# A change to a kernel

A Trainium2 kernel in Tile for eight cores. Each change is traced through the code before it is run; then its result is given, and at the end why.

## The reference

~~~python
import jax, jax.numpy as jnp
from jax import lax
import numpy as np
D_MODEL = 1024
BATCH = 1
SEQ = 1024
DEPTH = 1
POOL_GROUPS = 4
POOL_WINDOWS = (2, 4, 8, 16)
POOL_GROUP_W = 128
POOL_W = POOL_GROUPS * POOL_GROUP_W
POOL_OUT_GROUP_W = D_MODEL // POOL_GROUPS
ATTN_HEADS = 16
HEAD_DIM = 64
ATTN_W = ATTN_HEADS * HEAD_DIM
Q_BLOCK = 128
N_BRANCH = 2
IN_W = POOL_W + 3 * ATTN_W + ATTN_HEADS + N_BRANCH * D_MODEL
PEER_HEADS = 8
N_KEYS = 128
N_EXPERTS = N_KEYS * N_KEYS
PEER_HALF = 128
PEER_KEY_DIM = 2 * PEER_HALF
PEER_TOPK = 16
TOK_CHUNK = 128
N_MOD = 6
EPS = 1e-6
NEG_INF = -1e30
kernel_name = "hybrid_pool_fox_peer_adaln_block"
def rmsnorm(x, g):
    xf = x.astype(jnp.float32)
    y = xf * lax.rsqrt(jnp.mean(xf * xf, axis=-1, keepdims=True) + EPS)
    return (y * g.astype(jnp.float32)).astype(x.dtype)
def modulate(h, shift, scale):
    return h * (1.0 + scale[:, None, :]) + shift[:, None, :]
def causal_pool_mixer(u, w_pool, pool_scale):
    B, S, _ = u.shape
    ug = u.reshape(B, S, POOL_GROUPS, POOL_GROUP_W)
    cs = jnp.cumsum(ug.astype(jnp.float32), axis=1)
    pos = jnp.arange(S)
    means = []
    for g, w in enumerate(POOL_WINDOWS):
        csg = cs[:, :, g]
        lag = jnp.pad(csg, ((0, 0), (w, 0), (0, 0)))[:, :S]
        cnt = jnp.minimum(pos + 1, w).astype(jnp.float32)[None, :, None]
        means.append((csg - lag) / cnt)
    pooled = jnp.stack(means, axis=2).astype(u.dtype) - ug
    y = jnp.einsum('bsgc,gcd->bsgd', pooled, w_pool).reshape(B, S, D_MODEL)
    return y * pool_scale
def forgetting_attention(q, k, v, log_f):
    B, S, H, Dh = q.shape
    F = jnp.transpose(jnp.cumsum(log_f.astype(jnp.float32), axis=1), (0, 2, 1))
    scale = Dh ** -0.5
    outs = []
    for i in range(S // Q_BLOCK):
        q0 = i * Q_BLOCK
        L = q0 + Q_BLOCK
        s = jnp.einsum('bqhd,bkhd->bhqk', q[:, q0:L], k[:, :L],
                       preferred_element_type=jnp.float32) * scale
        s = s + F[:, :, q0:L, None] - F[:, :, None, :L]
        qpos = q0 + jnp.arange(Q_BLOCK)
        kpos = jnp.arange(L)
        s = jnp.where(kpos[None, :] <= qpos[:, None], s, NEG_INF)
        p = jax.nn.softmax(s, axis=-1).astype(v.dtype)
        outs.append(jnp.einsum('bhqk,bkhd->bqhd', p, v[:, :L]))
    return jnp.concatenate(outs, axis=1).reshape(B, S, H * Dh)
def peer_ffn(h, w_query, sub_keys, expert_u, expert_v):
    B, S, D = h.shape
    q = jnp.einsum('bsd,dk->bsk', h, w_query).reshape(B, S, PEER_HEADS, 2, PEER_HALF)
    sc = jnp.einsum('bshpc,hpnc->bshpn', q, sub_keys,
                    preferred_element_type=jnp.float32)
    s1, i1 = lax.top_k(sc[..., 0, :], PEER_TOPK)
    s2, i2 = lax.top_k(sc[..., 1, :], PEER_TOPK)
    cand_s = (s1[..., :, None] + s2[..., None, :]).reshape(B, S, PEER_HEADS, PEER_TOPK * PEER_TOPK)
    cand_i = (i1[..., :, None] * N_KEYS + i2[..., None, :]).reshape(B, S, PEER_HEADS, PEER_TOPK * PEER_TOPK)
    top_s, sel = lax.top_k(cand_s, PEER_TOPK)
    idx = jnp.take_along_axis(cand_i, sel, axis=-1)
    gates = jax.nn.softmax(top_s, axis=-1).astype(h.dtype)
    T = B * S
    n_chunks = T // TOK_CHUNK
    hc = h.reshape(n_chunks, TOK_CHUNK, D)
    ic = idx.reshape(n_chunks, TOK_CHUNK, PEER_HEADS, PEER_TOPK)
    gc = gates.reshape(n_chunks, TOK_CHUNK, PEER_HEADS, PEER_TOPK)
    def chunk(args):
        xc, ec, wc = args
        u = expert_u[ec]
        a = jax.nn.gelu(jnp.einsum('cd,chkd->chk', xc, u), approximate=False) * wc
        return jnp.einsum('chk,chkd->cd', a, expert_v[ec])
    out = lax.map(chunk, (hc, ic, gc))
    return out.reshape(B, S, D)
def setup_float32(seed: int = 0) -> dict:
    key = jax.random.key(0)
    ks = jax.random.split(key, 20)
    nrm = jax.random.normal
    d = D_MODEL
    x = nrm(ks[0], (BATCH, SEQ, d), jnp.float32)
    c = nrm(ks[1], (BATCH, d), jnp.float32)
    w_mod = nrm(ks[2], (DEPTH, d, N_MOD * d), jnp.float32) * (0.5 * d ** -0.5)
    b_mod = nrm(ks[3], (DEPTH, N_MOD * d), jnp.float32) * 0.02
    norm1_g = 1.0 + 0.02 * nrm(ks[4], (DEPTH, d), jnp.float32)
    w_in = nrm(ks[5], (DEPTH, d, IN_W), jnp.float32) * d ** -0.5
    b_f = jax.random.uniform(ks[6], (DEPTH, ATTN_HEADS), jnp.float32, 1.0, 4.0)
    w_pool = nrm(ks[7], (DEPTH, POOL_GROUPS, POOL_GROUP_W, POOL_OUT_GROUP_W), jnp.float32) * POOL_GROUP_W ** -0.5
    pool_scale = 1.0 + 0.02 * nrm(ks[8], (DEPTH, d), jnp.float32)
    w_out = nrm(ks[9], (DEPTH, d, d), jnp.float32) * d ** -0.5
    norm2_g = 1.0 + 0.02 * nrm(ks[10], (DEPTH, d), jnp.float32)
    peer_w_query = nrm(ks[11], (DEPTH, d, PEER_HEADS * PEER_KEY_DIM), jnp.float32) * d ** -0.5
    peer_sub_keys = nrm(ks[12], (DEPTH, PEER_HEADS, 2, N_KEYS, PEER_HALF), jnp.float32) * PEER_HALF ** -0.5
    peer_u = nrm(ks[13], (DEPTH, N_EXPERTS, d), jnp.float32) * d ** -0.5
    peer_v = nrm(ks[14], (DEPTH, N_EXPERTS, d), jnp.float32) * PEER_HEADS ** -0.5
    final_g = 1.0 + 0.02 * nrm(ks[15], (d,), jnp.float32)
    return {"x": x, "c": c, "w_mod": w_mod, "b_mod": b_mod, "norm1_g": norm1_g,
            "w_in": w_in, "b_f": b_f, "w_pool": w_pool, "pool_scale": pool_scale,
            "w_out": w_out, "norm2_g": norm2_g, "peer_w_query": peer_w_query,
            "peer_sub_keys": peer_sub_keys, "peer_u": peer_u, "peer_v": peer_v,
            "final_g": final_g}
def reference_float32(x, c, w_mod, b_mod, norm1_g, w_in, b_f, w_pool, pool_scale, w_out,
              norm2_g, peer_w_query, peer_sub_keys, peer_u, peer_v, final_g):
    B, S, D = x.shape
    for l in range(DEPTH):
        mod = jnp.einsum('bd,de->be', c, w_mod[l]) + b_mod[l]
        sh1, sc1, gt1, sh2, sc2, gt2 = jnp.split(mod, N_MOD, axis=-1)
        h = modulate(rmsnorm(x, norm1_g[l]), sh1, sc1)
        z = jnp.einsum('bsd,de->bse', h, w_in[l])
        o = 0
        u_pool = z[..., o:o + POOL_W]; o += POOL_W
        q = z[..., o:o + ATTN_W].reshape(B, S, ATTN_HEADS, HEAD_DIM); o += ATTN_W
        k = z[..., o:o + ATTN_W].reshape(B, S, ATTN_HEADS, HEAD_DIM); o += ATTN_W
        v = z[..., o:o + ATTN_W].reshape(B, S, ATTN_HEADS, HEAD_DIM); o += ATTN_W
        f_logit = z[..., o:o + ATTN_HEADS]; o += ATTN_HEADS
        g_a = jax.nn.sigmoid(z[..., o:o + D]); o += D
        g_b = jax.nn.sigmoid(z[..., o:o + D])
        y_a = causal_pool_mixer(u_pool, w_pool[l], pool_scale[l])
        log_f = jax.nn.log_sigmoid((f_logit + b_f[l]).astype(jnp.float32))
        y_b = forgetting_attention(q, k, v, log_f)
        y = g_a * y_a + g_b * y_b
        x = x + gt1[:, None, :] * jnp.einsum('bsd,de->bse', y, w_out[l])
        h2 = modulate(rmsnorm(x, norm2_g[l]), sh2, sc2)
        x = x + gt2[:, None, :] * peer_ffn(h2, peer_w_query[l], peer_sub_keys[l], peer_u[l], peer_v[l])
    return rmsnorm(x, final_g)
_drawn_inputs = setup_float32
def setup_float32(seed=0):
    import zlib
    import numpy as np
    out = dict(_drawn_inputs(seed))
    spreads = {}
    factors = {'norm1_g': 5.014, 'pool_scale': 19.243, 'norm2_g': 31.448, 'final_g': 7.76}
    for name, (base, spread) in spreads.items():
        noise = np.random.default_rng([zlib.crc32(name.encode()), seed]).standard_normal(out[name].shape)
        drawn = base * np.exp(spread * noise) if base else spread * noise
        out[name] = __import__('jax').numpy.asarray(drawn.astype(out[name].dtype))
    for name, factor in factors.items():
        out[name] = (out[name] * factor).astype(out[name].dtype)
    return out
def setup_inputs():
    return {k: jnp.asarray(v).astype(jnp.bfloat16) for k, v in setup_float32(0).items()}
def reference(**inputs):
    out = reference_float32(**{k: v.astype(jnp.float32) for k, v in inputs.items()})
    return jax.tree.map(lambda v: v.astype(jnp.bfloat16), out)
~~~

## The kernel

This version passes the check below. Parts that the changes do not touch are left out, as marked.

~~~python
import numpy as np
import ml_dtypes
import concourse.bass as bass
from concourse import mybir
from concourse.kernels.custom_comms import mesh
ALL = ("core_a", "core_b", "hbm")
G = [list(range(8))]
F32 = mybir.dt.float32
BF = mybir.dt.bfloat16
U32 = mybir.dt.uint32
AF = mybir.ActivationFunctionType
OP = mybir.AluOpType
AX = mybir.AxisListType
K = 1024
def input_shard_spec():
    return {
        "w_mod": (None, ALL, None),
        "c": (None, ALL),
        "b_f": (None, ALL),
        "w_pool": (None, ("core_a", "core_b"), None, "hbm"),
        "pool_scale": (None, ALL),
        "peer_u": (None, ALL, None),
        "peer_v": (None, ALL, None),
    }
def _tables():
    bf = ml_dtypes.bfloat16
    ident = np.eye(128, dtype=np.float32).astype(bf)
    tri = np.where(np.arange(128)[None, :] <= np.arange(128)[:, None], 0.0, -1e30).astype(bf)
    iota = np.broadcast_to(np.arange(128, dtype=np.float32), (128, 128)).astype(bf)
    ones = np.ones((128, 128), dtype=bf)
    triu = (np.arange(128)[:, None] <= np.arange(128)[None, :]).astype(np.float32).astype(bf)
    cst = np.concatenate([ident, tri, iota, ones, triu], axis=1)
    fsel = np.zeros((128, 1), dtype=np.float32)
    fsel[32] = fsel[96] = -1.0
    band = np.zeros((8, 128, 4, 128), dtype=bf)
    a, b = np.arange(128)[:, None], np.arange(128)[None, :]
    for c in range(8):
# ... lines 38 to 43 left out
        band[c, :, 3] = (first - band[c, :, 2].astype(np.float32)).astype(bf)
    return cst, fsel, band
def kernel(tc, ins, outs):
    nc = tc.nc
    V, S, P, T, SY = nc.vector, nc.scalar, nc.gpsimd, nc.tensor, nc.sync
    cst_np, fsel_np, band_np = _tables()
    cst_d = nc.inline_tensor(cst_np, name="cst_tab")
    fsel_d = nc.inline_tensor(fsel_np, name="fsel_tab")
    band_d = nc.inline_tensor(band_np, name="band_tab")
    with tc.sbuf_pool(name="arena", bufs=1) as pool, tc.psum_pool(name="ps", bufs=1) as psp:
        def at(off_k, shape, dt, name, bufs=1):
            return pool.tile(shape, dt, name=name, tag=name, offset=int(off_k * K), bufs=bufs)
        misc = [192 * K]
        def keep(shape, dt, name):
            n = int(np.prod(shape[1:])) * mybir.dt.size(dt)
            o = misc[0]
            misc[0] += (n + 31) // 32 * 32
            return pool.tile(shape, dt, name=name, tag=name, offset=o, bufs=1)
        def psa(shape, dt, name):
            return psp.tile(shape, dt, name=name, tag="a", bufs=4)
        def psb(shape, dt, name):
            return psp.tile(shape, dt, name=name, tag="b", bufs=2)
# ... lines 66 to 68 left out
        cT = keep([128, 1], BF, "cT")
        cst = keep([128, 640], BF, "cst")
        ident, tri, iota = cst[:, 0:128], cst[:, 128:256], cst[:, 256:384]
        ones, triu = cst[:, 384:512], cst[:, 512:640]
        S.dma_start(out=ident, in_=cst_d[:, 0:128])
        wm = at(48, [128, 2048], BF, "wm")
        wm2 = at(20, [128, 4096], BF, "wm2")
        SY.dma_start(out=wm[:], in_=ins["w_mod"][0, :, 0:2048])
        SY.dma_start(out=cT[:], in_=ins["c"][0, :].rearrange("(p k) -> p k", p=128))
        wi = ins["w_in"][0].rearrange("(k p) e -> p k e", p=128)
        wz, wn = {}, {}
        wn["v"] = at(112, [128, 8, 130], BF, "wnv")
        wz["v"] = at(99.75, [128, 8, 130], BF, "wzv")
        for n, nm in enumerate(("q", "k", "u", "ga", "gb")):
            wn[nm] = at(114.25 + 2 * n, [128, 8, 128], BF, "wn" + nm)
            wz[nm] = at(102 + 2 * n, [128, 8, 128], BF, "wz" + nm)
        xa = at(0, [128, 8, 1024], BF, "xa")
        xsrc = ins["x"][0].rearrange("(i p) d -> p i d", p=128)
        def xload(*ii):
            for i in ii:
                SY.dma_start(out=xa[:, i, :], in_=xsrc[:, i, :])
        xload(0, 1, 2, 3)
        SY.dma_start(out=wn["v"][:, :, 0:128], in_=wi[:, :, bass.ds(pid * 128 + 2560, 128)])
        SY.dma_start(out=wn["v"][:, :, 128:130], in_=wi[:, :, bass.ds(pid * 2 + 3584, 2)])
        vraw = at(62, [73, 128], BF, "vraw")
        for o, nm, n in ((0, "norm1_g", 8), (8, "norm2_g", 8), (24, "pool_scale", 1), (25, "b_mod", 48)):
            S.dma_start(out=vraw[o:o + n, :], in_=ins[nm][0].rearrange("(k p) -> k p", p=128))
        S.dma_start(out=vraw[16:24, :], in_=ins["final_g"].rearrange("(k p) -> k p", p=128))
        S.dma_start(out=cst[:, 128:640], in_=cst_d[:, 128:640])
        bfT = keep([128, 2], BF, "bfT")
        S.dma_start(out=bfT[:], in_=ins["b_f"][0:1, :].broadcast_to([128, 2]))
        E = mybir.EngineType
        ms = tc.manual_schedule(engines={E.PE, E.Activation, E.DVE, E.Pool})
        ms.__enter__()
        warm = keep([128, 1], F32, "warm")
        S.activation(out=warm[:], in_=epsT[:], func=AF.Sqrt)
        qz = [at(124.5, [128, 1024], BF, "qz0"), at(126.5, [128, 1024], BF, "qz1")]
        kz = [at(128.5, [128, 1024], BF, "kz0"), at(130.5, [128, 1024], BF, "kz1")]
        vz = [at(132.5, [128, 8, 128], BF, "vz0"), at(134.5, [128, 8, 128], BF, "vz1")]
        lz = at(162.25, [128, 2, 2, 8, 128], BF, "lz")
        ut = at(136.5, [128, 2, 8, 128], BF, "ut")
        wzero = at(188, [128, 512], BF, "wzero")
        V.memset(wzero[:], 0.0)
        wps = psb([128, 512], F32, "wps")
        for _ in range(8):
            T.matmul(wps[:], lhsT=wzero[:, 0:128], rhs=wzero[:], start=True, stop=True)
        P.memset(vz[0][:, :, 64:128], 0.0)
        P.memset(vz[1][:, :, 0:64], 0.0)
        P.memset(lz[:], 0.0)
        V.memset(qz[0][64:128], 0.0)
        V.memset(qz[1][0:64], 0.0)
        V.memset(qz[0][64:65], 1.0)
        V.memset(qz[0][96:97], 1.0)
        V.memset(qz[1][0:1], 1.0)
        V.memset(qz[1][32:33], 1.0)
        def modpart(w, n, nm):
            mps = psa([128, n], F32, "mps" + nm)
            for e in range(n):
                T.matmul(mps[:, e:e + 1], lhsT=w[:, e * 128:(e + 1) * 128], rhs=cT[:], start=True, stop=True)
            msend = keep([128, n], F32, "msend" + nm)
            msi = V.tensor_copy(out=msend[:], in_=mps[:])
            every = at(145 + int(nm), [128, 8, n], F32, "mev" + nm)
            mesh.tile_mesh_allgather_device(tc, every[:], msend[:], "R p f -> S p R f", replica_groups=G)
            return msi, every
        mod = keep([128, 48], F32, "mod")
        vecs = keep([128, 73], F32, "vecs")
        def modsum(every, e0, n):
            m = mod[:, e0:e0 + n]
            V.tensor_reduce(out=m, in_=every[:].rearrange("p r f -> p f r"), axis=AX.X, op=OP.add)
            V.tensor_tensor(out=m, in0=m, in1=vecs[:, 25 + e0:25 + e0 + n], op=OP.add)
        msi, every1 = modpart(wm, 16, "1")
        sh1, sc1, gt1 = mod[:, 0:8], mod[:, 8:16], mod[:, 16:24]
        sh2, sc2, gt2 = mod[:, 24:32], mod[:, 32:40], mod[:, 40:48]
        fsel = keep([128, 1], F32, "fsel")
        band = at(145, [128, 4, 128], BF, "band")
        wpool = keep([128, 128], BF, "wpool")
        xt = at(60, [128, 1024], BF, "xt")
        skr = at(56, [128, 16, 128], BF, "skr")
        urs = [pool.tile([128, 1024], BF, name="ur", tag="ur", offset=64 * K, bufs=8) for j in range(8)]
        def wload(nm, base):
            SY.dma_start(out=wn[nm][:], in_=wi[:, :, bass.ds(base, 128)])
        with tc.issue_after(msi.ins):
            wload("q", pid * 128 + 512)
            wload("k", pid * 128 + 1536)
            xload(4, 5, 6, 7)
            wload("u", (pid // 2) * 128)
            SY.dma_start(out=wm2[:], in_=ins["w_mod"][0, :, 2048:6144])
            SY.dma_start(out=fsel[:], in_=fsel_d[:, :])
            SY.dma_start(out=band[:], in_=band_d[bass.ds(pid, 1), :, :, :].rearrange("o p n f -> (o p) n f"))
            wload("ga", pid * 128 + 3600)
            wload("gb", pid * 128 + 4624)
            SY.dma_start(out=wpool[:], in_=ins["w_pool"][0, 0])
            SY.dma_start(out=xt[:], in_=ins["x"][0, bass.ds(pid * 128, 128), :])
            SY.dma_start(out=skr[:], in_=ins["peer_sub_keys"][0].rearrange("h s n c -> n (h s) c"))
            for j in range(8):
                SY.dma_start(out=urs[j][:], in_=ins["peer_u"][0, j * 128:(j + 1) * 128, :])
        ss = keep([128, 8], F32, "ss")
        rs_ = keep([128, 8], F32, "rs_")
        rsb = keep([128, 2, 8], BF, "rsb")
        rB = at(28, [128, 1024], F32, "rB")
        hA = at(32, [128, 8, 1024], BF, "hA")
        def xtr(i, e):
            t = psa([128, 8, 128], BF, "xps")
            for k in range(8):
                T.transpose(t[:, k, :], xa[:, i, k * 128:(k + 1) * 128], ident)
            (S.copy if e == "S" else V.tensor_copy)(out=hA[:, :, i * 128:(i + 1) * 128], in_=t[:])
        def jkt():
            return at(184, [128, 1024], BF, "jk", bufs=2)
        def gram(i):
            t = psa([128, 128], F32, "gram")
            for k in range(8):
                h = hA[:, k, i * 128:(i + 1) * 128]
                T.matmul(t[:], lhsT=h, rhs=h, start=(k == 0), stop=(k == 7))
            V.scalar_tensor_tensor(out=jkt()[:, 0:128], in0=t[:], scalar=1.0, in1=ident, op0=OP.mult, op1=OP.mult,
                                   accum_out=ss[:, i:i + 1])
        def square(i, e):
            if e == "S":
                S.activation(out=jkt()[:], in_=xa[:, i, :], func=AF.Square, accum_out=ss[:, i:i + 1])
            else:
                V.scalar_tensor_tensor(out=jkt()[:], in0=xa[:, i, :], scalar=1.0, in1=xa[:, i, :], op0=OP.mult,
                                       op1=OP.mult, accum_out=ss[:, i:i + 1])
        def rstd(hf):
            hs = slice(4 * hf, 4 * hf + 4)
            S.activation(out=rs_[:, hs], in_=ss[:, hs], func=AF.Sqrt, bias=epsT[:], scale=1.0 / 1024)
            V.reciprocal(out=rs_[:, hs], in_=rs_[:, hs])
            V.tensor_copy(out=rsb[:, 0, hs], in_=rs_[:, hs])
            V.tensor_tensor(out=rsb[:, 1, hs], in0=rs_[:, hs], in1=rsb[:, 0, hs], op=OP.subtract)
        def rbc(hf):
            t = psa([128, 512], F32, "rbp")
            for i in range(4):
                for s_ in range(2):
                    T.matmul(t[:, i * 128:(i + 1) * 128],
                             lhsT=rsb[:, s_, 4 * hf + i:4 * hf + i + 1].broadcast_to([128, 128]), rhs=ident,
                             start=(s_ == 0), stop=(s_ == 1))
            S.copy(out=rB[:, hf * 512:(hf + 1) * 512], in_=t[:])
        xtr(0, "V")
        vps = psa([128, 74], BF, "vps")
        T.transpose(vps[:, 0:73], vraw[:], ident[0:73, 0:73])
        V.tensor_copy(out=vecs[:], in_=vps[:, 0:73])
        xtr(1, "S")
        gram(0)
        xtr(2, "V")
        gram(1)
        xtr(3, "S")
        modsum(every1, 0, 16)
        g1s = keep([128, 8], F32, "g1s")
        V.scalar_tensor_tensor(out=g1s[:], in0=sc1, scalar=1.0, in1=vecs[:, 0:8], op0=OP.add, op1=OP.mult)
        sh1b = keep([128, 2, 8], BF, "sh1b")
        V.tensor_copy(out=sh1b[:, 0], in_=sh1)
        V.tensor_tensor(out=sh1b[:, 1], in0=sh1, in1=sh1b[:, 0], op=OP.subtract)
        def wscale(nm, eng, k0=0, k1=8):
            n = wn[nm].shape[2]
            eng.tensor_tensor(out=wz[nm][:, k0:k1], in0=wn[nm][:, k0:k1],
                              in1=g1s[:, k0:k1].unsqueeze(2).broadcast_to([128, k1 - k0, n]), op=OP.mult)
        for k in range(8):
            if k > 4:
                S.activation(out=wz["v"][:, k], in_=wn["v"][:, k], func=AF.Copy, scale=g1s[:, k:k + 1])
            else:
                V.tensor_scalar(out=wz["v"][:, k], in0=wn["v"][:, k], scalar1=g1s[:, k:k + 1], scalar2=None, op0=OP.mult)
        wscale("q", P)
        gram(2)
        gram(3)
        rstd(0)
        vB = keep([128, 130], F32, "vB")
        bqp = keep([128, 3], F32, "bqp")
        def vbias():
            t = psa([128, 130], F32, "vbp")
            for k in range(8):
                for s_ in range(2):
                    T.matmul(t[:], lhsT=sh1b[:, s_, k:k + 1].broadcast_to([128, 128]), rhs=wn["v"][:, k, :],
                             start=(k == 0 and s_ == 0), stop=(k == 7 and s_ == 1))
            V.tensor_copy(out=vB[:], in_=t[:])
            V.tensor_tensor(out=vB[:, 128:130], in0=vB[:, 128:130], in1=bfT[:], op=OP.add)
        def cbias(n, nm, c):
            t = psa([128, 1], F32, "cbp")
            for k in range(8):
                for s_ in range(2):
                    T.matmul(t[:], lhsT=wn[nm][:, k, :], rhs=sh1b[:, s_, k:k + 1],
                             start=(k == 0 and s_ == 0), stop=(k == 7 and s_ == 1))
            V.tensor_scalar(out=bqp[:, n:n + 1], in0=t[:], scalar1=c, scalar2=None, op0=OP.mult)
        ps05 = keep([128, 1], F32, "ps05")
        V.tensor_scalar(out=ps05[:], in0=vecs[:, 24:25], scalar1=0.5, scalar2=None, op0=OP.mult)
        def zmm(w, hf, name):
            t = psa([128, 512], F32, name)
            for k in range(8):
                T.matmul(t[:], lhsT=w[:, k, 0:128], rhs=hA[:, k, hf * 512:(hf + 1) * 512],
                         start=(k == 0), stop=(k == 7))
            return t
        def tk(ap, hf):
            return ap[:, hf * 512:(hf + 1) * 512]
# ... lines 259 to 261 left out
        zvt = at(176, [128, 8, 130], F32, "zvt")
        def zv(i0, n):
            t = psa([128, 3, 130], F32, "zv")
            for i in range(n):
                for k in range(8):
                    T.matmul(t[:, i, :], lhsT=hA[:, k, (i0 + i) * 128:(i0 + i + 1) * 128], rhs=wz["v"][:, k, :],
                             start=(k == 0), stop=(k == 7))
            for i in range(n):
                V.scalar_tensor_tensor(out=zvt[:, i0 + i, :], in0=t[:, i, :], scalar=rs_[:, i0 + i:i0 + i + 1], in1=vB[:],
                                       op0=OP.mult, op1=OP.add)
        def vcopy(hf):
            hs = slice(4 * hf, 4 * hf + 4)
            for a in range(2):
                P.tensor_copy(out=vz[a][:, hs, 64 * a:64 * a + 64], in_=zvt[:, hs, 64 * a:64 * a + 64])
        def zu(hf):
            t = psa([128, 4, 128], F32, "zu")
            for i in range(4):
                for k in range(8):
                    T.matmul(t[:, i, :], lhsT=hA[:, k, (4 * hf + i) * 128:(4 * hf + i + 1) * 128], rhs=wz["u"][:, k, :],
                             start=(k == 0), stop=(k == 7))
            for i in range(4):
                j = 4 * hf + i
                S.activation(out=ut[:, 0, j, :], in_=t[:, i, :], func=AF.Copy, scale=rs_[:, j:j + 1])
                V.scalar_tensor_tensor(out=ut[:, 1, j, :], in0=t[:, i, :], scalar=rs_[:, j:j + 1], in1=ut[:, 0, j, :],
                                       op0=OP.mult, op1=OP.subtract)
        def zqk(hf):
            t = zmm(wz["q"], hf, "zq")
            z = at(16, [128, 512], F32, "zt", bufs=2)
            V.scalar_tensor_tensor(out=z[:], in0=t[:], scalar=0.125, in1=tk(rB, hf), op0=OP.mult, op1=OP.mult)
            for a in range(2):
                hs = slice(64 * a, 64 * a + 64)
                S.activation(out=tk(qz[a][hs], hf), in_=z[hs], func=AF.Identity, bias=bqp[hs, 0:1])
            t = zmm(wz["k"], hf, "zk")
            V.tensor_tensor(out=tk(kz[0][0:64], hf), in0=t[0:64], in1=tk(rB[0:64], hf), op=OP.mult)
            V.tensor_tensor(out=tk(kz[1][64:128], hf), in0=t[64:128], in1=tk(rB[64:128], hf), op=OP.mult)
        def pooling(hf):
            t = psa([128, 4, 128], F32, "pool")
            for i in range(4 * hf, 4 * hf + 4):
                if i:
                    terms = [(0, i, 0), (1, i, 0), (0, i - 1, 1), (1, i - 1, 1)]
                else:
                    terms = [(0, 0, 2), (0, 0, 3), (1, 0, 2)]
                for n, (s_, ti, b) in enumerate(terms):
                    T.matmul(t[:, i % 4, :], lhsT=ut[:, s_, ti, :], rhs=band[:, b, :], start=(n == 0),
                             stop=(n == len(terms) - 1))
            (S.copy if hf else V.tensor_copy)(out=tk(pl, hf), in_=t[:].rearrange("p i t -> p (i t)"))
        fx = keep([128, 2, 8, 2], F32, "fx")
        fe = keep([128, 8, 2], F32, "fe")
        zm = keep([128, 8, 2], F32, "zm")
        fb = keep([128, 2, 2, 8, 2], BF, "fb")
        def forget0():
            zf = zvt[:, :, 128:130]
            V.tensor_scalar(out=zm[:], in0=zf, scalar1=0.0, scalar2=None, op0=OP.min)
            V.scalar_tensor_tensor(out=fe[:], in0=zm[:], scalar=2.0, in1=zf, op0=OP.mult, op1=OP.subtract)
            S.activation(out=fe[:], in_=fe[:], func=AF.Exp)
            S.activation(out=fe[:], in_=fe[:], func=AF.Ln, bias=1.0)
        def forget1():
            V.tensor_tensor(out=fx[:, 0], in0=fe[:], in1=zm[:], op=OP.subtract)
            for a in range(2):
                V.tensor_tensor_scan(out=fx[:, 1, :, a], data0=ones[:, 0:8], data1=fx[:, 0, :, a], initial=0.0,
                                     op0=OP.mult, op1=OP.add)
            V.tensor_tensor(out=fx[:, 1], in0=fx[:, 1], in1=fx[:, 0], op=OP.subtract)
            V.tensor_copy(out=fb[:, 0], in_=fx[:])
            V.tensor_tensor(out=fb[:, 1], in0=fx[:], in1=fb[:, 0], op=OP.subtract)
            for s_ in range(2):
                for a in range(2):
                    c0 = 64 * (1 - a)
                    for c1 in (c0, c0 + 32):
                        V.tensor_copy(out=lz[:, s_, :, :, c1], in_=fb[:, s_, :, :, a])
        fps, fhi = [], at(172, [128, 1024], BF, "fhi")
        def frows_mm():
            fps.append(psb([128, 1024], F32, "fps"))
            for i in range(8):
                for n, (s_, kd) in enumerate(((0, 0), (0, 1), (1, 0), (1, 1))):
                    T.matmul(fps[0][:, i * 128:(i + 1) * 128], lhsT=lz[:, s_, kd, i, :], rhs=(ones if kd else triu),
                             start=(n == 0), stop=(n == 3))
        def frows_hi():
            for hf in range(2):
                S.copy(out=tk(fhi, hf), in_=tk(fps[0], hf))
        def frows_kz():
            for hf in range(2):
                for a in range(2):
                    hs = slice(64 - 64 * a, 128 - 64 * a)
                    V.scalar_tensor_tensor(out=tk(kz[a][hs], hf), in0=tk(fhi[hs], hf), scalar=fsel[hs, 0:1],
                                           in1=tk(fps[0][hs], hf), op0=OP.mult, op1=OP.add)
        def gate_out(n, hf, t):
            z = at(16, [128, 512], F32, "zt", bufs=2)
            V.tensor_tensor(out=z[:], in0=t[:], in1=tk(rB, hf), op=OP.mult)
            c = 1 if n == "ga" else 2
            S.activation(out=tk((yaG if n == "ga" else tgb)[:], hf), in_=z[:], func=AF.Tanh, scale=0.5,
                         bias=bqp[:, c:c + 1])
        def gate(n, hf):
            gate_out(n, hf, zmm(wz[n], hf, "z" + n))
        def yap(hf):
            cs = slice(hf * 512, (hf + 1) * 512)
            t2 = psa([128, 512], F32, "yap")
            T.matmul(t2[:], lhsT=wpool[:], rhs=pl[:, cs], start=True, stop=True)
            t2s = at(141 + 2 * hf, [128, 512], F32, "t2s%d" % hf)
            S.activation(out=t2s[:], in_=t2[:], func=AF.Copy, scale=ps05[:])
            V.scalar_tensor_tensor(out=yaG[:, cs], in0=yaG[:, cs], scalar=1.0, in1=t2s[:], op0=OP.add, op1=OP.mult)
        vbias()
        cbias(0, "q", 0.125)
        zv(0, 3)
        zv(3, 1)
        rbc(0)
        vcopy(0)
        wscale("k", V)
        zqk(0)
        for i in range(4, 8):
            square(i, "SSVS"[i % 4])
            xtr(i, "VSVV"[i % 4])
        rstd(1)
        wscale("u", P)
        zv(4, 3)
        zv(7, 1)
        S.activation(out=warm[:], in_=hA[:, 7, 1023:1024], func=AF.Exp, scale=0.0)
        rbc(1)
        forget0()
        vcopy(1)
        wscale("ga", P)
        wscale("gb", P)
        forget1()
        zqk(1)
        frows_mm()
        frows_hi()
        S.activation(out=warm[:], in_=warm[:], func=AF.Exp, scale=0.0)
        cbias(1, "ga", 0.5)
        cbias(2, "gb", 0.5)
        frows_kz()
        _, every2 = modpart(wm2, 32, "2")
        zu(0)
        zu(1)
        pooling(0)
        pooling(1)
        modsum(every2, 16, 32)
        g2s = keep([128, 8], F32, "g2s")
        V.scalar_tensor_tensor(out=g2s[:], in0=sc2, scalar=1.0, in1=vecs[:, 8:16], op0=OP.add, op1=OP.mult)
        wout = at(176, [128, 8, 1024], BF, "wout")
        SY.dma_start(out=wout[:], in_=ins["w_out"][0].rearrange("(k p) e -> p k e", p=128))
        wqs = []
        def wqload(c4):
            wqs.append(at(80 + 8 * c4, [128, 2, 2048], BF, "wq%d" % c4))
            SY.dma_start(out=wqs[c4][:],
                         in_=ins["peer_w_query"][0, c4 * 256:(c4 + 1) * 256, :].rearrange("(k p) e -> p k e", p=128))
        for c4 in range(3):
            wqload(c4)
        ysend = at(50, [128, 8, 128], BF, "ysend")
        units = [(i, a) for i in range(7, -1, -1) for a in range(2)]
        pend, ybs = [], {}
        sps_, st_, p_, ptp_, pt_ = {}, {}, {}, {}, {}
        def s_mm(n):
            i, a = units[n]
            L = (i + 1) * 128
            D = L - 128
            sps = sps_[n] = psb([128, 1024], F32, "sps")
            for o in range(0, D, 512):
                w = min(512, D - o)
                T.matmul(sps[:, o:o + w], lhsT=qz[a][:, D:L], rhs=kz[a][:, o:o + w], start=True, stop=True)
            T.matmul(sps[:, D:L], lhsT=qz[a][:, D:L], rhs=kz[a][:, D:L], start=True, stop=False)
            T.matmul(sps[:, D:L], lhsT=ident, rhs=tri, start=False, stop=True)
        def s_max(n):
            L = (units[n][0] + 1) * 128
            st = st_[n] = pool.tile([128, 4], F32, name="st", tag="st", offset=(174 * K), bufs=6)
            V.tensor_reduce(out=st[:, 0:1], in_=sps_[n][:, 0:L], axis=AX.X, op=OP.max, negate=True)
        def s_exp(n):
            L = (units[n][0] + 1) * 128
            p = p_[n] = at(162.25, [128, 1024], BF, "p", bufs=4)
            S.activation(out=p[:, 0:L], in_=sps_[n][:, 0:L], func=AF.Exp, bias=st_[n][:, 0:1],
                         accum_out=st_[n][:, 1:2])
        def s_norm(n):
            L = (units[n][0] + 1) * 128
            st, p = st_[n], p_[n]
            V.reciprocal(out=st[:, 2:3], in_=st[:, 1:2])
            P.tensor_scalar(out=p[:, 0:L], in0=p[:, 0:L], scalar1=st[:, 2:3], scalar2=0.5, op0=OP.mult, op1=OP.mult)
        def p_tr(n):
            i, a = units[n]
            ptp = psa([128, 8, 128], BF, "ptp")
            for j in range(i + 1):
                T.transpose(ptp[:, j, :], p_[n][:, j * 128:(j + 1) * 128], ident)
            pt = pt_[n] = at(154.25, [128, 8, 128], BF, "pt", bufs=3)
            (V.tensor_copy if a else S.copy)(out=pt[:, 0:i + 1, :], in_=ptp[:, 0:i + 1, :])
        def p_v(n):
            i, a = units[n]
            if a == 0:
                ybs[i] = psa([128, 128], F32, "ybp")
            for j in range(i + 1):
                T.matmul(ybs[i][:], lhsT=vz[a][:, j, :], rhs=pt_[n][:, j, :], start=(a == 0 and j == 0),
                         stop=(a == 1 and j == i))
        def y_out(i):
            cs = slice(i * 128, i * 128 + 128)
            yt = at(151.25, [128, 128], F32, "yt", bufs=2)
            V.scalar_tensor_tensor(out=yt[:], in0=tgb[:, cs], scalar=1.0, in1=ybs[i][:], op0=OP.add, op1=OP.mult)
            P.tensor_tensor(out=ysend[:, i, :], in0=yaG[:, cs], in1=yt[:], op=OP.add)
        gz = {}
        def gate_mm(nm, hf, k0):
            if k0 == 0:
                gz[nm] = psa([128, 512], F32, "z" + nm)
            for k in range(k0, k0 + 2):
                T.matmul(gz[nm][:], lhsT=wz[nm][:, k, 0:128], rhs=hA[:, k, hf * 512:(hf + 1) * 512], start=(k == 0),
                         stop=(k == 7))
            if k0 == 6:
                gate_out(nm, hf, gz[nm])
        work = [lambda k0=k0: gate_mm("gb", 1, k0) for k0 in range(0, 8, 2)] + [lambda: yap(1)]
        work += [lambda nm=nm, k0=k0: gate_mm(nm, 0, k0) for nm in ("ga", "gb") for k0 in range(0, 8, 2)]
        work.append(lambda: yap(0))
        gate("ga", 1)
        N = len(units)
        for n in range(N + 6):
            if n < N:
                s_mm(n)
                s_max(n)
                s_exp(n)
            if 1 <= n <= N:
                s_norm(n - 1)
            if n >= 6 and units[n - 6][1] == 1:
                y_out(units[n - 6][0])
            if n >= 1 and work:
                work.pop(0)()
            if 3 <= n < N + 3:
                p_tr(n - 3)
            if 5 <= n < N + 5:
                p_v(n - 5)
        ms.__exit__(None, None, None)
        wqload(3)
        yrecv = keep([128, 8, 128], BF, "yrecv")
        mesh.tile_mesh_alltoall_device(tc, yrecv[:], ysend[:], replica_groups=G)
        xT = keep([128, 8, 128], BF, "xT")
        xtp = psa([128, 8, 128], BF, "xtp")
        for k in range(8):
            T.transpose(xtp[:, k, :], xt[:, k * 128:(k + 1) * 128], ident)
        S.copy(out=xT[:], in_=xtp[:])
        UT = at(0, [128, 16, 8, 128], BF, "UT")
        skT = at(60, [128, 16, 128], BF, "skT")
        for b in range(2):
            tp = psa([128, 8, 128], BF, "tp")
            for k in range(8):
                T.transpose(tp[:, k, :], skr[:, b * 8 + k, :], ident)
            nc.any.tensor_copy(out=skT[:, b * 8:b * 8 + 8, :], in_=tp[:])
        uev = []
        def utrans(j, eng, big=False):
            ur = urs[j] if j < 8 else at(144, [128, 1024], BF, "ur2", bufs=8)
            if j >= 8:
                SY.dma_start(out=ur[:], in_=ins["peer_u"][0, j * 128:(j + 1) * 128, :])
            tp = (psb if big else psa)([128, 8, 128], BF, "tp")
            for k in range(8):
                T.transpose(tp[:, k, :], ur[:, k * 128:(k + 1) * 128], ident)
            def ev(e):
                {"S": S.copy, "V": V.tensor_copy}[e](out=UT[:, j], in_=tp[:])
            if eng:
                ev(eng)
            else:
                uev.append(ev)
        for j in range(6):
            utrans(j, "SV"[j % 2])
        S.activation(out=warm[:], in_=ysend[:, 0, 0:1], func=AF.Sqrt, scale=0.0, bias=epsT[:])
# ... lines 517 to 519 left out
        for m in range(8):
            t = psa([128, 128], F32, "prj")
            for r in range(8):
                T.matmul(t[:], lhsT=wout[:, r, m * 128:(m + 1) * 128],
                         rhs=yrecv[:, r, :], start=(r == 0), stop=(r == 7))
            V.scalar_tensor_tensor(out=x1[:, m, :], in0=t[:], scalar=gt1[:, m:m + 1], in1=xT[:, m, :],
                                   op0=OP.mult, op1=OP.add)
            S.activation(out=sq2[:, m, :], in_=x1[:, m, :], func=AF.Square)
            P.tensor_scalar(out=xg[:, m, :], in0=x1[:, m, :], scalar1=g2s[:, m:m + 1], scalar2=None, op0=OP.mult)
        ssp = psa([128, 128], F32, "n2ss")
        for k in range(8):
            T.matmul(ssp[:], lhsT=ones, rhs=sq2[:, k, :], start=(k == 0), stop=(k == 7))
# ... lines 532 to 534 left out
        S.activation(out=rr2[:], in_=ssp[:], func=AF.Sqrt, bias=epsT[:], scale=1.0 / 1024)
        V.reciprocal(out=rr2[:], in_=rr2[:])
        h2T = keep([128, 2, 8, 64], BF, "h2T")
        for kh in range(2):
            ks = slice(4 * kh, 4 * kh + 4)
            V.tensor_tensor(out=xg[:, ks, :], in0=xg[:, ks, :], in1=rr2[:].unsqueeze(1).broadcast_to([128, 4, 128]),
                            op=OP.mult)
        for k in range(8):
            o, i_ = h2T[:, :, k, :], xg[:, k, :].rearrange("p (h t) -> p h t", h=2)
            if k < 4:
                S.activation(out=o, in_=i_, func=AF.Identity, bias=sh2[:, k:k + 1])
            else:
                V.tensor_scalar(out=o, in0=i_, scalar1=sh2[:, k:k + 1], scalar2=None, op0=OP.add)
        for n, f in enumerate(uev):
# ... lines 549 to 555 left out
        def qmm(b):
            t = psa([128, 4, 128], F32, "qp")
            for m in range(4):
                hp = b * 4 + m
                for k in range(8):
                    T.matmul(t[:, m, :], lhsT=wqs[k // 2][:, k % 2, hp * 128:(hp + 1) * 128], rhs=h2T[:, :, k, :],
                             start=(k == 0), stop=(k == 7))
            S.copy(out=qpT[:, b * 4:b * 4 + 4, :], in_=t[:])
        def smm(b):
            t = psa([128, 4, 128], F32, "scp")
            for m in range(4):
                hp = b * 4 + m
                T.matmul(t[:, m, :], lhsT=qpT[:, hp, :], rhs=skT[:, hp, :], start=True, stop=True)
            S.copy(out=sc[:, b * 4:b * 4 + 4, :], in_=t[:])
# ... lines 570 to 577 left out
        P.tensor_copy(out=ic16[:], in_=iota[:, 0:16].unsqueeze(2).broadcast_to([128, 16, 16]))
        io8 = at(176, [128, 128, 8], BF, "io8")
        P.tensor_copy(out=io8[:], in_=iota.unsqueeze(2).broadcast_to([128, 128, 8]))
# ... lines 581 to 586 left out
        NEG = -3.0e38
# ... lines 588 to 595 left out
        V.tensor_copy(out=ib[:], in_=i16[:])
# ... lines 597 to 605 left out
        V.tensor_tensor(out=cd[:, :, 0:64].rearrange("p h (a b) -> p h a b", a=8),
                        in0=s1[:, :, 0:8].unsqueeze(3).broadcast_to([128, 8, 8, 8]),
                        in1=s2[:, :, 0:8].unsqueeze(2).broadcast_to([128, 8, 8, 8]), op=OP.add)
        V.tensor_tensor(out=cd[:, :, 64:72], in0=s1[:, :, 0:1].broadcast_to([128, 8, 8]), in1=s2[:, :, 8:16], op=OP.add)
        V.tensor_tensor(out=cd[:, :, 72:80], in0=s2[:, :, 0:1].broadcast_to([128, 8, 8]), in1=s1[:, :, 8:16], op=OP.add)
# ... lines 611 to 620 left out
        V.tensor_tensor(out=gm[:], in0=gv[:], in1=gv[:, :, 0:1].broadcast_to([128, 8, 16]), op=OP.subtract)
        S.activation(out=gm[:], in_=gm[:], func=AF.Exp)
        gs = keep([128, 8], F32, "gs")
        V.tensor_reduce(out=gs[:], in_=gm[:], axis=AX.X, op=OP.add)
        V.reciprocal(out=gs[:], in_=gs[:])
        gb16 = at(166.5, [128, 128], BF, "gb16")
        V.tensor_tensor(out=gb16[:].rearrange("p (h k) -> p h k", h=8), in0=gm[:],
                        in1=gs[:].unsqueeze(2).broadcast_to([128, 8, 16]), op=OP.mult)
        gif = gi[:].rearrange("p h k -> p (h k)")
        aI = at(160.5, [128, 128], U32, "aI")
        V.tensor_single_scalar(out=aI[:], in_=gif, scalar=3, op=OP.logical_shift_right)
        bI = at(161, [128, 128], U32, "bI")
        V.tensor_single_scalar(out=bI[:], in_=gif, scalar=7, op=OP.bitwise_and)
        pos = at(161.5, [128, 128], F32, "pos")
        V.tensor_copy(out=pos[:], in_=gif)
        m0 = at(162, [128, 128], F32, "m0")
        V.tensor_scalar(out=m0[:], in0=pos[:], scalar1=64.0, scalar2=None, op0=OP.is_lt)
        m2 = at(162.5, [128, 128], F32, "m2")
        V.tensor_scalar(out=m2[:], in0=pos[:], scalar1=72.0, scalar2=None, op0=OP.is_ge)
        af = at(163, [128, 128], F32, "af")
        V.tensor_tensor(out=af[:], in0=aI[:], in1=m0[:], op=OP.mult)
        t1 = at(163.5, [128, 128], F32, "t1")
        V.scalar_tensor_tensor(out=t1[:], in0=pos[:], scalar=-64.0, in1=m2[:], op0=OP.add, op1=OP.mult)
        ab = at(164, [128, 128], BF, "ab")
        V.tensor_tensor(out=ab[:], in0=af[:], in1=t1[:], op=OP.add)
        bf_ = at(164.25, [128, 128], F32, "bf_")
        V.tensor_tensor(out=bf_[:], in0=bI[:], in1=m0[:], op=OP.mult)
        V.tensor_tensor(out=m0[:], in0=m0[:], in1=m2[:], op=OP.add)
        V.tensor_scalar(out=m0[:], in0=m0[:], scalar1=-1.0, scalar2=1.0, op0=OP.mult, op1=OP.add)
        V.scalar_tensor_tensor(out=t1[:], in0=pos[:], scalar=-56.0, in1=m0[:], op0=OP.add, op1=OP.mult)
        bb = at(164.75, [128, 128], BF, "bb")
        V.tensor_tensor(out=bb[:], in0=bf_[:], in1=t1[:], op=OP.add)
# ... lines 653 to 669 left out
        V.tensor_copy(out=prT[:], in_=trp[:])
        wrecv = []
        for hf in range(2):
# ... lines 673 to 675 left out
                def bc(n):
                    return prT[:, n, tk0:tk0 + 8].unsqueeze(1).broadcast_to([128, 128, 8])
# ... lines 678 to 693 left out
        for hf in range(2):
# ... lines 695 to 701 left out
        def bk(ap, n):
            return ap.unsqueeze(2).broadcast_to([128, 8, n])
        for hf in range(2):
# ... lines 705 to 732 left out
            def f0():
                if pi < len(pieces) - 1:
                    V.tensor_reduce(out=x2[:], in_=ro[:].rearrange("p r m t -> p m t r"), axis=AX.X, op=OP.add)
                    acc = x2
                else:
                    acc = psa([128, 8, n], F32, "rsum")
                    for r in range(8):
                        T.matmul(acc[:], lhsT=ident, rhs=ro[:, r], start=(r == 0), stop=(r == 7))
                V.tensor_tensor(out=x2[:], in0=acc[:], in1=bk(gt2, n), op=OP.mult)
                V.tensor_tensor(out=x2[:], in0=x2[:], in1=x1[:, :, t0:t0 + n], op=OP.add)
                S.activation(out=sq[:], in_=x2[:], func=AF.Square)
                V.tensor_tensor(out=xf[:], in0=x2[:], in1=bk(fg, n), op=OP.mult)
# ... lines 745 to 757 left out
            def f2():
                mesh.tile_mesh_allgather_device(tc, fa_[0:n], fo[0:n], "R p f -> S p R f", replica_groups=G)
                SY.dma_start(out=outs[0][0].rearrange("(r p) d -> p r d", p=128)[t0:t0 + n], in_=fa_[0:n])
            return f0, f1, f2
        S.activation(out=warm[:], in_=act[:, 15, 1, 7, 63:64], func=AF.Sqrt, scale=0.0, bias=epsT[:])
# ... lines 763 to 772 left out
~~~

## The check

Each version is built for the chip and then run in the instruction-level simulator with its race detector on. The run must end, and the outputs must be finite and agree with the reference within bounds. A version can fail by a data race, a semaphore race, a deadlock, NaN or inf, wrong values, a read of memory that it has not written, or a refusal by the build. The simulator fills memory that was never written with NaN and refuses most reads of bytes that still belong to an earlier tile. Tile gives a tile its slot at its first write; tiles of one tag take their slots in the order in which the code first writes them, while other ready work may be reordered; a deadlock over slots is found when the kernel is built. The race detector takes semaphore waits and drains, with what follows from them, as order. Queue order serves between TensorE's matmuls and transposes, except in the row-tile case below; on another engine it does not order a compute instruction's write after an earlier compute instruction's read, whatever the distance. It also counts as data races, when nothing orders them, two engines on one PSUM bank and 32-partition quadrant, reads included; two matmuls from different row tiles of one tiling mode into one bank and quadrant; and two Pool instructions in which different Q7 cores both read or both write the same 16 partitions, the cores being counted from each operand's start partition. A wait on an engine's compute instruction covers its earlier compute instructions. Most reads of SBUF or PSUM bytes last written under another tensor's name are refused, padding included.

## Change 1, to the kernel above

~~~diff
--- before.py
+++ after.py
@@ -78,30 +78,35 @@
         wi = ins["w_in"][0].rearrange("(k p) e -> p k e", p=128)
         wz, wn = {}, {}
         wn["v"] = at(112, [128, 8, 130], BF, "wnv")
-        wz["v"] = at(99.75, [128, 8, 130], BF, "wzv")
+        wz["v"] = at(104, [128, 8, 130], BF, "wzv")
         for n, nm in enumerate(("q", "k", "u", "ga", "gb")):
             wn[nm] = at(114.25 + 2 * n, [128, 8, 128], BF, "wn" + nm)
-            wz[nm] = at(102 + 2 * n, [128, 8, 128], BF, "wz" + nm)
+            if n < 3:
+                wz[nm] = at(106.25 + 2 * n if n < 2 else 152.25, [128, 8, 128], BF, "wz" + nm)
         xa = at(0, [128, 8, 1024], BF, "xa")
         xsrc = ins["x"][0].rearrange("(i p) d -> p i d", p=128)
         def xload(*ii):
             for i in ii:
                 SY.dma_start(out=xa[:, i, :], in_=xsrc[:, i, :])
-        xload(0, 1, 2, 3)
+        xload(0, 1)
+        SY.dma_start(out=xa[:, 2:4, :], in_=xsrc[:, 2:4, :])
         SY.dma_start(out=wn["v"][:, :, 0:128], in_=wi[:, :, bass.ds(pid * 128 + 2560, 128)])
         SY.dma_start(out=wn["v"][:, :, 128:130], in_=wi[:, :, bass.ds(pid * 2 + 3584, 2)])
         vraw = at(62, [73, 128], BF, "vraw")
-        for o, nm, n in ((0, "norm1_g", 8), (8, "norm2_g", 8), (24, "pool_scale", 1), (25, "b_mod", 48)):
+        def vload(o, nm, n):
             S.dma_start(out=vraw[o:o + n, :], in_=ins[nm][0].rearrange("(k p) -> k p", p=128))
-        S.dma_start(out=vraw[16:24, :], in_=ins["final_g"].rearrange("(k p) -> k p", p=128))
-        S.dma_start(out=cst[:, 128:640], in_=cst_d[:, 128:640])
+        vload(0, "norm1_g", 8)
+        vload(25, "b_mod", 48)
         bfT = keep([128, 2], BF, "bfT")
-        S.dma_start(out=bfT[:], in_=ins["b_f"][0:1, :].broadcast_to([128, 2]))
         E = mybir.EngineType
         ms = tc.manual_schedule(engines={E.PE, E.Activation, E.DVE, E.Pool})
         ms.__enter__()
         warm = keep([128, 1], F32, "warm")
         S.activation(out=warm[:], in_=epsT[:], func=AF.Sqrt)
+        vload(8, "norm2_g", 8)
+        vload(24, "pool_scale", 1)
+        S.dma_start(out=vraw[16:24, :], in_=ins["final_g"].rearrange("(k p) -> k p", p=128))
+        S.dma_start(out=bfT[:], in_=ins["b_f"][0:1, :].broadcast_to([128, 2]))
         qz = [at(124.5, [128, 1024], BF, "qz0"), at(126.5, [128, 1024], BF, "qz1")]
         kz = [at(128.5, [128, 1024], BF, "kz0"), at(130.5, [128, 1024], BF, "kz1")]
         vz = [at(132.5, [128, 8, 128], BF, "vz0"), at(134.5, [128, 8, 128], BF, "vz1")]
@@ -117,10 +122,6 @@
         P.memset(lz[:], 0.0)
         V.memset(qz[0][64:128], 0.0)
         V.memset(qz[1][0:64], 0.0)
-        V.memset(qz[0][64:65], 1.0)
-        V.memset(qz[0][96:97], 1.0)
-        V.memset(qz[1][0:1], 1.0)
-        V.memset(qz[1][32:33], 1.0)
         def modpart(w, n, nm):
             mps = psa([128, n], F32, "mps" + nm)
             for e in range(n):
@@ -137,6 +138,10 @@
             V.tensor_reduce(out=m, in_=every[:].rearrange("p r f -> p f r"), axis=AX.X, op=OP.add)
             V.tensor_tensor(out=m, in0=m, in1=vecs[:, 25 + e0:25 + e0 + n], op=OP.add)
         msi, every1 = modpart(wm, 16, "1")
+        P.memset(qz[0][64:65], 1.0)
+        P.memset(qz[0][96:97], 1.0)
+        P.memset(qz[1][0:1], 1.0)
+        P.memset(qz[1][32:33], 1.0)
         sh1, sc1, gt1 = mod[:, 0:8], mod[:, 8:16], mod[:, 16:24]
         sh2, sc2, gt2 = mod[:, 24:32], mod[:, 32:40], mod[:, 40:48]
         fsel = keep([128, 1], F32, "fsel")
@@ -158,6 +163,10 @@
             wload("ga", pid * 128 + 3600)
             wload("gb", pid * 128 + 4624)
             SY.dma_start(out=wpool[:], in_=ins["w_pool"][0, 0])
+            SY.dma_start(out=cst[:, 128:640], in_=cst_d[:, 128:640])
+        def late_loads():
+            for t in [xt, skr] + urs:
+                V.memset((t[0:1, 0, 0:1] if len(t.shape) == 3 else t[0:1, 0:1]), 0.0)
             SY.dma_start(out=xt[:], in_=ins["x"][0, bass.ds(pid * 128, 128), :])
             SY.dma_start(out=skr[:], in_=ins["peer_sub_keys"][0].rearrange("h s n c -> n (h s) c"))
             for j in range(8):
@@ -168,14 +177,14 @@
         rB = at(28, [128, 1024], F32, "rB")
         hA = at(32, [128, 8, 1024], BF, "hA")
         def xtr(i, e):
-            t = psa([128, 8, 128], BF, "xps")
+            t = (psb if i in (4, 5) else psa)([128, 8, 128], BF, "xps")
             for k in range(8):
                 T.transpose(t[:, k, :], xa[:, i, k * 128:(k + 1) * 128], ident)
             (S.copy if e == "S" else V.tensor_copy)(out=hA[:, :, i * 128:(i + 1) * 128], in_=t[:])
         def jkt():
             return at(184, [128, 1024], BF, "jk", bufs=2)
         def gram(i):
-            t = psa([128, 128], F32, "gram")
+            t = psb([128, 128], F32, "gram")
             for k in range(8):
                 h = hA[:, k, i * 128:(i + 1) * 128]
                 T.matmul(t[:], lhsT=h, rhs=h, start=(k == 0), stop=(k == 7))
@@ -202,14 +211,14 @@
                              start=(s_ == 0), stop=(s_ == 1))
             S.copy(out=rB[:, hf * 512:(hf + 1) * 512], in_=t[:])
         xtr(0, "V")
-        vps = psa([128, 74], BF, "vps")
+        xtr(1, "S")
+        vps = psb([128, 74], BF, "vps")
         T.transpose(vps[:, 0:73], vraw[:], ident[0:73, 0:73])
         V.tensor_copy(out=vecs[:], in_=vps[:, 0:73])
-        xtr(1, "S")
+        xtr(2, "V")
         gram(0)
-        xtr(2, "V")
+        xtr(3, "S")
         gram(1)
-        xtr(3, "S")
         modsum(every1, 0, 16)
         g1s = keep([128, 8], F32, "g1s")
         V.scalar_tensor_tensor(out=g1s[:], in0=sc1, scalar=1.0, in1=vecs[:, 0:8], op0=OP.add, op1=OP.mult)
@@ -273,15 +282,17 @@
             hs = slice(4 * hf, 4 * hf + 4)
             for a in range(2):
                 P.tensor_copy(out=vz[a][:, hs, 64 * a:64 * a + 64], in_=zvt[:, hs, 64 * a:64 * a + 64])
-        def zu(hf):
-            t = psa([128, 4, 128], F32, "zu")
-            for i in range(4):
+        def zu_mm(t, tiles):
+            for i in tiles:
                 for k in range(8):
-                    T.matmul(t[:, i, :], lhsT=hA[:, k, (4 * hf + i) * 128:(4 * hf + i + 1) * 128], rhs=wz["u"][:, k, :],
+                    T.matmul(t[:, i % 4, :], lhsT=hA[:, k, i * 128:(i + 1) * 128], rhs=wz["u"][:, k, :],
                              start=(k == 0), stop=(k == 7))
+        def zu_out(hf, t):
             for i in range(4):
                 j = 4 * hf + i
                 S.activation(out=ut[:, 0, j, :], in_=t[:, i, :], func=AF.Copy, scale=rs_[:, j:j + 1])
+            for i in range(4):
+                j = 4 * hf + i
                 V.scalar_tensor_tensor(out=ut[:, 1, j, :], in0=t[:, i, :], scalar=rs_[:, j:j + 1], in1=ut[:, 0, j, :],
                                        op0=OP.mult, op1=OP.subtract)
         def zqk(hf):
@@ -366,9 +377,12 @@
         rbc(0)
         vcopy(0)
         wscale("k", V)
+        square(4, "S")
+        square(5, "S")
+        square(6, "V")
         zqk(0)
+        square(7, "S")
         for i in range(4, 8):
-            square(i, "SSVS"[i % 4])
             xtr(i, "VSVV"[i % 4])
         rstd(1)
         wscale("u", P)
@@ -377,9 +391,12 @@
         S.activation(out=warm[:], in_=hA[:, 7, 1023:1024], func=AF.Exp, scale=0.0)
         rbc(1)
         forget0()
+        msi2, every2 = modpart(wm2, 32, "2")
+        late_loads()
         vcopy(1)
-        wscale("ga", P)
-        wscale("gb", P)
+        for n, nm in enumerate(("ga", "gb")):
+            wz[nm] = at(2 * n, [128, 8, 128], BF, "wz" + nm)
+            wscale(nm, P)
         forget1()
         zqk(1)
         frows_mm()
@@ -388,23 +405,15 @@
         cbias(1, "ga", 0.5)
         cbias(2, "gb", 0.5)
         frows_kz()
-        _, every2 = modpart(wm2, 32, "2")
-        zu(0)
-        zu(1)
-        pooling(0)
-        pooling(1)
-        modsum(every2, 16, 32)
-        g2s = keep([128, 8], F32, "g2s")
-        V.scalar_tensor_tensor(out=g2s[:], in0=sc2, scalar=1.0, in1=vecs[:, 8:16], op0=OP.add, op1=OP.mult)
+        zu0 = psa([128, 4, 128], F32, "zu")
+        zu_mm(zu0, range(4))
         wout = at(176, [128, 8, 1024], BF, "wout")
         SY.dma_start(out=wout[:], in_=ins["w_out"][0].rearrange("(k p) e -> p k e", p=128))
         wqs = []
-        def wqload(c4):
+        for c4 in range(4):
             wqs.append(at(80 + 8 * c4, [128, 2, 2048], BF, "wq%d" % c4))
             SY.dma_start(out=wqs[c4][:],
                          in_=ins["peer_w_query"][0, c4 * 256:(c4 + 1) * 256, :].rearrange("(k p) e -> p k e", p=128))
-        for c4 in range(3):
-            wqload(c4)
         ysend = at(50, [128, 8, 128], BF, "ysend")
         units = [(i, a) for i in range(7, -1, -1) for a in range(2)]
         pend, ybs = [], {}
@@ -461,10 +470,18 @@
                          stop=(k == 7))
             if k0 == 6:
                 gate_out(nm, hf, gz[nm])
-        work = [lambda k0=k0: gate_mm("gb", 1, k0) for k0 in range(0, 8, 2)] + [lambda: yap(1)]
+        zu1 = []
+        def zu1_mm(i0):
+            if i0 == 0:
+                zu1.append(psa([128, 4, 128], F32, "zu"))
+            zu_mm(zu1[0], range(4 + i0, 6 + i0))
+            if i0 == 2:
+                zu_out(1, zu1[0])
+        work = [lambda: zu_out(0, zu0)] + [lambda i0=i0: zu1_mm(i0) for i0 in (0, 2)]
+        work += [lambda k0=k0: gate_mm("ga", 1, k0) for k0 in range(0, 8, 2)] + [lambda: pooling(1)]
+        work += [lambda k0=k0: gate_mm("gb", 1, k0) for k0 in range(0, 8, 2)] + [lambda: yap(1), lambda: pooling(0)]
         work += [lambda nm=nm, k0=k0: gate_mm(nm, 0, k0) for nm in ("ga", "gb") for k0 in range(0, 8, 2)]
         work.append(lambda: yap(0))
-        gate("ga", 1)
         N = len(units)
         for n in range(N + 6):
             if n < N:
@@ -475,14 +492,17 @@
                 s_norm(n - 1)
             if n >= 6 and units[n - 6][1] == 1:
                 y_out(units[n - 6][0])
-            if n >= 1 and work:
-                work.pop(0)()
+            for _ in range(2 if n < 8 else 1):
+                if work:
+                    work.pop(0)()
             if 3 <= n < N + 3:
                 p_tr(n - 3)
             if 5 <= n < N + 5:
                 p_v(n - 5)
+        modsum(every2, 16, 32)
+        g2s = keep([128, 8], F32, "g2s")
+        V.scalar_tensor_tensor(out=g2s[:], in0=sc2, scalar=1.0, in1=vecs[:, 8:16], op0=OP.add, op1=OP.mult)
         ms.__exit__(None, None, None)
-        wqload(3)
         yrecv = keep([128, 8, 128], BF, "yrecv")
         mesh.tile_mesh_alltoall_device(tc, yrecv[:], ysend[:], replica_groups=G)
         xT = keep([128, 8, 128], BF, "xT")
~~~

### Trace

1. The diff, in order.
   - `wz["v"]` moves to 104K, q and k to 106.25K and 108.25K, u to 152.25K. ga and gb are not made here.
   - The `xa` loads of tiles 2 and 3 become one DMA. Some `vraw` loads and the `bfT` load move behind the warm activation. `cst[:, 128:640]` moves to SY.
   - Four single-partition `qz` memsets move from V to P, after `modpart(wm, 16, "1")`.
   - `late_loads` adds ten one-element V memsets before the `xt`, `skr` and `urs` DMAs.
   - `xtr(4)`, `xtr(5)`, `gram` and `vps` use PSUM tag b.
   - `zu` is split into `zu_mm` and `zu_out`. The squares are reordered.
   - `modpart(wm2, ...)` is earlier, and ga and gb get slots at 0K and 2K.
   - All four `wq` loads stand before the loop. The work list has 23 items, two per trip while `n < 8`. `modsum(every2, ...)` follows the loop.

2. Do the new offsets overlap live tiles? `wz["v"]` is 8*130*2 = 2080 bytes, so it ends at 106.03K, below q at 106.25K. k ends at 110.25K, below `wnv` at 112K. `wq3` covers 104K to 112K. Its DMA is written after `zv(7, 1)` and `zqk(1)`, the last readers of v, q and k, so it waits for their releases. `wq2` ends at 104K.

3. u takes 152.25K to 154.25K, between the end of `yt` (151.25K plus two slots of 512 bytes) and `pt` at 154.25K. The homes of `pl`, `yaG` and `tgb` are in left-out lines. Their first writes come from `pooling(1)` and the ga and gb gates, at trip 3 or later, and u's last read is `zu1_mm(2)` at trip 1. An overlap there would only be a reuse after the last read.

4. ga and gb at 0K to 4K reuse bytes of `xa`. Its last readers are `square(7, "S")` and `xtr(7, ...)`, both written before `wscale(nm, P)`. `UT` at 0K is first written after the loop. The new slot starts after a release that covers those readers.

5. Is anything read before it is written? `vraw` rows 0-7, 8-15, 16-23, 24 and 25-72 all have DMAs before `vps`. `ones` and `triu` are first read in `forget1` and `frows_mm`, `tri` in `s_mm`, all after the SY load of `cst`. `bfT` is written before `vbias`. The memsets of `late_loads` write the same tile names as the following DMAs, and each DMA waits for its memset. Every byte read later comes from the DMA.

6. PSUM tag b: `wps`, `vps`, gram 0 to 3, xtr 4 and 5, `fps`, then `sps`. `wps` is never read, and each of the others has its evacuation written before the next tag-b tile, so two slots turn over. With `xtr(2)` before `gram(0)`, V copies `xtr(2)` and then reduces `gram(0)`, which matches the order on PE.

7. PSUM tag a in the loop. Trip 0 runs `zu_out(0, zu0)` and half of zu1. Trip 1 ends zu1 and opens ga. Trip 3 closes ga, runs `pooling(1)` and opens `ptp`. Trips 4 and 5 run gb. Trip 6 runs `yap(1)` and `pooling(0)`. Trips 7 to 9 run ga of half 0, trips 10 to 13 gb, trip 14 `yap(0)`. At most a gate, a `ybp` and a `ptp` are open together: three of four slots.
   Could a fixed rotation block gb at trips 10 to 13? Its fourth later tile, `ptp` of trip 12, comes before its end at trip 13. The old list placed gb on the same trips 10 to 13, so that pattern was already built. Slots also come from a free pool, and one is free.

8. Are the values ready? `y_out(7)` is at trip 7, after `yap(1)` at trip 6. `y_out(3)` belongs to unit 9, at trip 15, after `yap(0)` at trip 14. `pooling(1)` needs `ut` tile 3 from `zu_out(0)` at trip 0. `g2s`, `gt1` and `sh2` are first used after the loop. The arithmetic is unchanged.

9. The added Pool instructions. Before them stand `P.memset(vz[0][:, :, 64:128], 0.0)`, the one on `vz[1]`, and `P.memset(lz[:], 0.0)`, all from partition 0 over 128 partitions. After them comes `wscale("q", P)`, also from partition 0. The new ones start at 64, 96, 0 and 32. The bytes themselves are first zeroed by V, for example `V.memset(qz[0][64:128], 0.0)`, and that cross-engine overwrite gets a wait.

10. Which Q7 core writes which partitions? Counting from the start partition, `P.memset(lz[:], 0.0)` has core 4 write 64-79. `P.memset(qz[0][64:65], 1.0)` has core 0 write partition 64, in the same group of 16. The same holds for 96 (cores 6 and 0) and 32 (cores 2 and 0). By the check, two different cores writing the same 16 partitions race unless ordered, and different bytes do not excuse it.

11. Does any wait order the pair? The Trainium skill's GPSIMD page says that consecutive Pool instructions are not a barrier between cores: a core goes on to the next instruction when its own share is done. The new memset waits for the V memset of `qz`. Before it V runs the `wzero` and `qz` memsets, and none of these needs a Pool result. `lz` and `qz` share no bytes, so no data dependence joins them. The mesh code's instructions are not printed. On the other side, `wscale("q", P)` waits for V's `g1s`, which comes from `every1` and `vecs`. The first printed reader of the ones rows is PE's `s_mm`, much later. So `P.memset(qz[1][32:33], 1.0)` (core 0) and `wscale("q", P)` (core 2 on 32-47) have no printed order. Whether Tile adds a wait for this core hazard is not stated. With byte dependences alone it would not.

12. Remaining places. `modpart(wm2, ...)` needs `wm2`, whose DMA is written before it and reuses no earlier tile's bytes, so no cycle forms. `wout` at 176K waits for `zvt`, `jk` and `wzero`, whose users come earlier. One-partition memsets at 0, 32, 64 and 96 are ordinary operands.

13. Weighing. Space, slots, initial writes and values all close. The remaining fault is the Pool pair of steps 10 and 11, which does not depend on timing. The forecast is a data race reported between a one-partition `qz` memset and a neighbouring full-height Pool write. The doubt is whether Tile orders such pairs by itself.

Verdict before the run: it fails with a data race (chance of passing: 42 in 100).

### Result

The version passed the check.

## Why change 1 passed

A near version gave wrong values:

~~~text
AssertionError: relative error 4.966231e-01 > 2e-2
assert 0.49662305486651126 < 0.02
~~~

From that version to this one (the hunks that bear on the fault; 11 others are left out):

~~~diff
--- before.py
+++ after.py
@@ -469,11 +475,8 @@
             if i0 == 0:
                 zu1.append(psa([128, 4, 128], F32, "zu"))
-            for i in range(i0, i0 + 2):
-                for k in range(8):
-                    T.matmul(zu1[0][:, i, :], lhsT=hA[:, k, (4 + i) * 128:(5 + i) * 128], rhs=wz["u"][:, k, :],
-                             start=(k == 0), stop=(k == 7))
+            zu_mm(zu1[0], range(4 + i0, 6 + i0))
             if i0 == 2:
                 zu_out(1, zu1[0])
-        work = [lambda i0=i0: zu1_mm(i0) for i0 in (0, 2)]
+        work = [lambda: zu_out(0, zu0)] + [lambda i0=i0: zu1_mm(i0) for i0 in (0, 2)]
         work += [lambda k0=k0: gate_mm("ga", 1, k0) for k0 in range(0, 8, 2)] + [lambda: pooling(1)]
         work += [lambda k0=k0: gate_mm("gb", 1, k0) for k0 in range(0, 8, 2)] + [lambda: yap(1), lambda: pooling(0)]
@@ -490,5 +493,5 @@
             if n >= 6 and units[n - 6][1] == 1:
                 y_out(units[n - 6][0])
-            for _ in range(2 if n < 6 else 1):
+            for _ in range(2 if n < 8 else 1):
                 if work:
                     work.pop(0)()
~~~

The place where it could most easily have broken is the trip on which `yap(0)` runs. `yaG` first holds only the tanh of gate ga. `yap` rewrites it in place: `out=yaG[:, cs], in0=yaG[:, cs], scalar=1.0, in1=t2s[:]`. `y_out(3)` reads columns 384 to 511 of that tile at trip 15, and inside a trip `y_out` is written ahead of the work items.

The new list has 23 items. `range(2 if n < 8 else 1)` takes 16 in trips 0 to 7, and the last, `yap(0)`, falls on trip 14. `yap(1)` falls on trip 6, ahead of `y_out(7)` at trip 7. Each runs in the last trip that is early enough: one trip later it would follow its first reader, since `y_out` stands ahead of the work items.

The near version has 22 items and `range(2 if n < 6 else 1)`: 12 in trips 0 to 5, then one a trip, so `yap(0)` comes at trip 15, after `y_out(3)`. Tile keeps accesses to a tile in written order, so the read of ungated tanh values is legal and synchronised. Token tile 3 is wrong but finite, which fits the relative error of 4.966231e-01 and no race report. The message names no tile, so tile 3 is likely; the schedule count comes from the code.

The trace in hindsight. Step 8 counted the decisive trips correctly. Steps 11 and 13 went wrong by turning a doubt into the forecast. Step 11 says "Whether Tile adds a wait for this core hazard is not stated", and step 13 still ranks the pair of `P.memset(qz[1][32:33], 1.0)` and `wscale("q", P)` as the remaining fault.

The core count in step 10 is right, and the hazard is real on trn2 where nothing orders the pair. What was assumed is that no order exists. Tile writes the semaphores here; the printed lines of the kernel write none, so a missing data dependence in the source did not prove a missing wait.

The printed hunks of the near diff do not touch these Pool memsets, but 11 hunks are left out, so whether that version has them is not shown. This version has the pair and passed with no race reported. Which wait orders it is not visible in the printed lines, and the pass settles nothing about the chip.

To carry over. When a change re-paces a work list inside a software-pipelined loop, recount the trip and the place within the trip of each in-place rewrite against its first reader, because Tile synchronises a read written too early without complaint. A pair with no printed order, in a kernel whose waits Tile writes, is a doubt and not yet a race.
